# A change to a kernel

A Trainium2 kernel in Tile for eight cores. Each change is traced through the code before it is run; then its result is given, and at the end why.

## The inputs

From the reference program:

~~~python
D_MODEL = 1024
BATCH = 1
SEQ = 512
DEPTH = 2
HEAD_DIM = 64
MIX_WIDTH = D_MODEL
FOURIER_WIDTH = MIX_WIDTH // 2
N_HEADS = (MIX_WIDTH - FOURIER_WIDTH) // HEAD_DIM
N_KV_HEADS = 2
KV_GROUP = N_HEADS // N_KV_HEADS
WINDOW = 128
BLOCK = 128
ROPE_THETA = 10000.0
D_FF = 2816
CONV_WIDTH = 3
EPS = 1e-6
Q_COLS = N_HEADS * HEAD_DIM
KV_COLS = N_KV_HEADS * HEAD_DIM
IN_COLS = FOURIER_WIDTH + Q_COLS + 2 * KV_COLS
kernel_name = "hybrid_fourier_swa_convffn_encoder"
_drawn_inputs = setup_float32
def setup_float32(seed: int = 0) -> dict:
    key = jax.random.key(0)
    ks = jax.random.split(key, 16)
    f32 = jnp.float32
    res_scale = (2.0 * DEPTH) ** -0.5
    def nrm(k, shape, scale):
        return jax.random.normal(k, shape, f32) * scale
    return {
        "x": nrm(ks[0], (BATCH, SEQ, D_MODEL), 1.0),
        "norm1": 1.0 + nrm(ks[1], (DEPTH, D_MODEL), 0.02),
        "w_in": nrm(ks[2], (DEPTH, D_MODEL, IN_COLS), D_MODEL ** -0.5),
        "w_fourier": nrm(ks[3], (DEPTH, FOURIER_WIDTH, FOURIER_WIDTH), FOURIER_WIDTH ** -0.5),
        "b_fourier": nrm(ks[4], (DEPTH, FOURIER_WIDTH), 0.02),
        "q_norm": 1.0 + nrm(ks[5], (DEPTH, HEAD_DIM), 0.02),
        "k_norm": 1.0 + nrm(ks[6], (DEPTH, HEAD_DIM), 0.02),
        "sink": nrm(ks[7], (DEPTH, N_HEADS), 0.5),
        "g_fourier_out": 1.0 + nrm(ks[8], (DEPTH, FOURIER_WIDTH), 0.02),
        "g_attn_out": 1.0 + nrm(ks[9], (DEPTH, Q_COLS), 0.02),
        "w_o": nrm(ks[10], (DEPTH, MIX_WIDTH, D_MODEL), MIX_WIDTH ** -0.5 * res_scale),
        "norm2": 1.0 + nrm(ks[11], (DEPTH, D_MODEL), 0.02),
        "w_up": nrm(ks[12], (DEPTH, D_MODEL, 2 * D_FF), D_MODEL ** -0.5),
        "conv_w": nrm(ks[13], (DEPTH, CONV_WIDTH, 2 * D_FF), CONV_WIDTH ** -0.5),
        "conv_b": nrm(ks[14], (DEPTH, 2 * D_FF), 0.02),
        "w_down": nrm(ks[15], (DEPTH, D_FF, D_MODEL), D_FF ** -0.5 * res_scale),
    }
def setup_float32(seed=0):
    import zlib
    import numpy as np
    out = dict(_drawn_inputs(seed))
    spreads = {}
    factors = {'norm1': 3.169,
     'b_fourier': 3.3,
     'q_norm': 6.724,
     'k_norm': 7.362,
     'sink': 8.0,
     'g_fourier_out': 6.714,
     'g_attn_out': 5.834,
     'norm2': 5.515,
     'conv_b': 5.217}
    for name, (base, spread) in spreads.items():
        noise = np.random.default_rng([zlib.crc32(name.encode()), seed]).standard_normal(out[name].shape)
        drawn = base * np.exp(spread * noise) if base else spread * noise
        out[name] = __import__('jax').numpy.asarray(drawn.astype(out[name].dtype))
    for name, factor in factors.items():
        out[name] = (out[name] * factor).astype(out[name].dtype)
    return out
def setup_inputs():
    return {k: jnp.asarray(v).astype(jnp.bfloat16) for k, v in setup_float32(0).items()}
~~~

## The kernel

This version passes the check below. Parts that the changes do not touch are left out, as marked.

~~~python
import numpy as np
import ml_dtypes
import concourse.bass as bass
from concourse import mybir
from concourse.libnrt import PhysicalAddress
from concourse.replica_groups import get_dma_mask_from_physical, logical_to_physical_core_id
BF = mybir.dt.bfloat16
HF = mybir.dt.float16
F32 = mybir.dt.float32
I32 = mybir.dt.int32
ACTF = mybir.ActivationFunctionType
ALU = mybir.AluOpType
ALL = ("core_a", "core_b", "hbm")
GROUPS = [list(range(8))]
NEG = -60000.0
def input_shard_spec():
    return {"w_down": (None, ALL, None), "x": (None, ALL, None)}
def _tok(r, f):
    return 64 * r + f
def _consts():
    bf = ml_dtypes.bfloat16
    n = 512
    own = np.array([[_tok(r, f) for f in range(64)] for r in range(8)])
    gtok = np.array([[[_tok(r, 4 * p + g) for g in range(4)] for p in range(16)] for r in range(8)]).reshape(128, 4)
    idx = np.arange(n)
    ang = 2.0 * np.pi * ((idx[:, None] * idx[None, :]) % n) / n
    C = np.cos(ang) / np.sqrt(n)
    S = np.sin(ang) / np.sqrt(n)
# ... lines 29 to 35 left out
    inv = 1.0 / (10000.0 ** (np.arange(0, d, 2, dtype=np.float32) / d))
    a = own[:, None, :].astype(np.float32) * inv[None, :, None]
    cos = np.cos(a)
    sin = np.sin(a)
# ... lines 40 to 42 left out
    natural = own.reshape(-1)
    maskT = np.where(np.abs(own[:, :, None] - natural[None, None, :]) <= 128, 0.0, NEG)
    seld = np.zeros((128, 112), np.float32)
    for p in range(128):
# ... lines 47 to 54 left out
def kernel(tc, ins, outs):
    nc = tc.nc
    K = {k: nc.inline_tensor(v, name="cst_" + k) for k, v in _consts().items()}
    out = outs[0]
    from contextlib import ExitStack
    with ExitStack() as st:
        cp = st.enter_context(tc.sbuf_pool(name="const", bufs=1))
        wp = st.enter_context(tc.sbuf_pool(name="wts", bufs=1))
        ap = st.enter_context(tc.sbuf_pool(name="act", bufs=1))
        tp = st.enter_context(tc.sbuf_pool(name="tmp", bufs=1))
        tq = st.enter_context(tc.sbuf_pool(name="tmp2", bufs=2))
        pools = {t: st.enter_context(tc.psum_pool(name="ps" + t, bufs=n)) for t, n in (("a", 2), ("t", 4), ("b", 1), ("s", 1))}
        def ct(shape, dt, name):
            return cp.tile(shape, dt, name=name)
        dma = nc.sync.dma_start
        eye = ct([128, 128], BF, "eye")
        nc.gpsimd.memset(eye[:], 1.0)
        nc.gpsimd.affine_select(out=eye[:], in_=eye[:], compare_op=ALU.is_equal, fill=0.0, base=0,
                                pattern=[[-1, 128]], channel_multiplier=1)
        eye = eye[:]
# ... lines 75 to 78 left out
        for b_ in range(2):
            nc.gpsimd.tensor_copy(pv4[:, :, b_], ev[:, :, 1 - b_])
        nc.gpsimd.tensor_copy(dupm.rearrange("p (a b) -> p a b", a=2), eye[:, 0:64].unsqueeze(1).to_broadcast([128, 2, 64]))
        nc.gpsimd.tensor_copy(swpm.rearrange("p (a b) -> p a b", a=2), perm[:, 0:64].unsqueeze(1).to_broadcast([128, 2, 64]))
        nc.vector.memset(blk64, 0.0)
        for o in (slice(0, 64), slice(64, 128)):
            nc.vector.memset(blk64[o, o], 1.0 / 64)
        selw = ct([128, 136], HF, "selw")
# ... lines 87 to 91 left out
        cmat = ct([128, 4, 128], BF, "cmat")
        one1k, one512, one1, epsm = [cmat[:, i, :] for i in range(4)]
        hi = float(ml_dtypes.bfloat16(1e-6))
        for ap_, v in ((one1k, 1.0 / 1024), (epsm, 0.0), (epsm[0:1], hi), (epsm[32:33], 1e-6 - hi),
                       (one512, 1.0 / 512), (one1, 1.0)):
            nc.vector.memset(ap_, v)
# ... lines 98 to 106 left out
        prow = ct([128, 128], BF, "prow")
        nc.gpsimd.memset(prow[:], 0.0)
        W = [{}, {}]
        for l in range(2):
            W[l]["up"] = wp.tile([128, 8, 2, 352], BF, name=f"wup{l}")
            W[l]["dn"] = wp.tile([128, 3, 1024], BF, name=f"wdn{l}")
        def load_in(l, parts, us=(0, 4)):
            wi = ins["w_in"][l].rearrange("(k p) c -> p k c", p=128)
            res = []
            for nm in parts:
                lo, n = {"kv": (1024, 256), "u": (0, 512), "q": (512, 512)}[nm]
                if nm not in W[l]:
                    W[l][nm] = wp.tile([128, 8, n], BF, name="w" + nm)
                d = 8 if nm == "kv" else 4
                for c in (0,) if nm == "kv" else us:
                    res.append(dma(out=W[l][nm][:, c:c + d, :], in_=wi[:, c:c + d, lo:lo + n]))
            return res
        bfp = [ct([128, 512], BF, f"bfp{l}") for l in range(2)]
        for l in range(2):
            nc.gpsimd.memset(bfp[l][:], 0.0)
        def load_f(l):
            W[l]["f"] = wp.tile([128, 4, 512], BF, name="wf")
            return [dma(out=W[l]["f"][:, m:m + 2], in_=ins["w_fourier"][l].rearrange("(p m) c -> p m c", m=4)[:, m:m + 2])
                    for m in (0, 2)] + [dma(out=bfp[l][0:1, :], in_=ins["b_fourier"][l:l + 1, :])]
        def load_oa(l, hhs=(0, 1)):
            if "oa" not in W[l]:
                W[l]["oa"] = wp.tile([128, 4, 1024], BF, name="woa")
            return [dma(out=W[l]["oa"][64 * hh:64 * hh + 64],
                        in_=ins["w_o"][l, 512 + 256 * hh:768 + 256 * hh, :].rearrange("(i d) c -> d i c", d=64))
                    for hh in hhs]
        def load_of(l, es=(0, 1)):
            if "of" not in W[l]:
                W[l]["of"] = wp.tile([128, 4, 1024], BF, name="wof")
            return [dma(out=W[l]["of"][:, :, 512 * e:512 * e + 512],
                        in_=ins["w_o"][l, 0:512, 512 * e:512 * e + 512].rearrange("(k p) c -> p k c", p=128)) for e in es]
        def load_up(l, gvs=(0, 1), ks_=((0, 8),)):
            wu_ = ins["w_up"][l].rearrange("(k p) f -> p k f", p=128)
            return [dma(out=W[l]["up"][:, k0:k1, gv, :], in_=wu_[:, k0:k1, bass.ds(pid * 352 + 2816 * gv, 352)])
                    for gv in gvs for k0, k1 in ks_]
        def load_dn(l):
            wd_ = ins["w_down"][l]
            return [dma(out=W[l]["dn"][:, 0:2, :], in_=wd_[0:256, :].rearrange("(j p) c -> p j c", p=128)),
                    dma(out=W[l]["dn"][0:96, 2, :], in_=wd_[256:352, :])]
# ... lines 150 to 164 left out
        def load_mask(l):
            return [dma(out=kkt[o, l, hh, :], in_=K["maskT"][bass.ds(pid * 64, 64), :])
                    for hh, o in ((0, slice(64, 128)), (1, slice(0, 64)))]
# ... lines 168 to 171 left out
        def load_dft():
            r = [dma(out=seq[:, 0, 0:512], in_=K["seq"][bass.ds(pid * 128, 128), :])]
            r += [dma(out=dft[:].rearrange("p a b c -> p (a b c)"), in_=K["dft"][:, :])]
            return r + load_f(0)
        seld = ct([128, 112], BF, "seld")
        eyef = ct([128, 128], F32, "eyef")
        def load_rows():
            d_ = dma
            d_(out=prow[32:40, :], in_=ins["g_fourier_out"][:, :].rearrange("l (k p) -> (l k) p", p=128))
            for hh in range(2):
                d_(out=prow[40:48, 64 * hh:64 * hh + 64],
                   in_=ins["g_attn_out"][:, 256 * hh:256 * hh + 256].rearrange("l (i d) -> l i d", d=64))
            d_(out=prow2[:], in_=ins["norm2"][:, :].rearrange("l (k p) -> (l k) p", p=128))
        def load_rest():
            r = load_oa(0) + load_of(0)
            r.append(dma(out=crow[0:6], in_=ins["conv_w"][:, :, :].rearrange("l t (g c) -> (l t) g c", g=2)[:, :, bass.ds(pid * 352, 352)]))
            r.append(dma(out=crow[6:8], in_=ins["conv_b"][:, :].rearrange("l (g c) -> l g c", g=2)[:, :, bass.ds(pid * 352, 352)]))
            return r + load_up(0, (0,))
        ones64 = ct([128, 64], BF, "ones64")
# ... lines 191 to 193 left out
        def psum(shape, dt=F32, tag="a"):
            return pools[tag].tile(shape, dt, name="p" + tag, tag=tag)
        def warm(n, tag="t"):
            pw = psum([128, 512], F32, tag)
            for _ in range(n):
                nc.tensor.matmul(pw[:], eye, mats[:, 0:4, :], start=True, stop=True)
        def gate(d, on=None):
            tc.add_manual_dep(d.ins, (on or cc.last_trigger).ins.name,
                              mybir.DependencyInfo(mybir.DependencyClass.Sync, mybir.DependencyReason.DATA),
                              reason="bulk load after the send")
        def chain(ops):
            for a_, b_ in zip(ops, ops[1:]):
                tc.add_manual_dep(b_.ins, a_.ins.name, mybir.DependencyInfo(
                    mybir.DependencyClass.NoSync, mybir.DependencyReason.SCHED_ONLY), reason="order")
        st.enter_context(tc.manual_schedule(engines={mybir.EngineType.PE, mybir.EngineType.Activation, mybir.EngineType.Pool}))
        nc.scalar.activation(dum[:, 2:3], ones64[:, 0:1], ACTF.Abs_reciprocal_sqrt)
        xT = ap.tile([128, 8, 64], F32, name="xT0")
# ... lines 211 to 222 left out
        warm(2)
        nc.gpsimd.tensor_copy(bck[0:8].rearrange("p j (h c) -> p (j h) c", h=2),
                              eye[0:8, 0:8].unsqueeze(2).to_broadcast([8, 8, 64]))
        sinkf = ct([128, 8], F32, "sinkf")
# ... lines 227 to 229 left out
        ctab = ct([128, 2, 2, 2, 64], F32, "ctab")
        def params_qk(mid):
            parq = ct([64, 4], BF, "parq")
            pp_ = psum([64, 4], BF, "t")
            nc.tensor.transpose(pp_[:], prowq[:], eye[0:4, 0:4])
            nc.vector.tensor_copy(parq[:], pp_[:])
            mid()
            pq_ = psum([128, 2, 4], F32, "t")
            for a_ in range(2):
                nc.tensor.matmul(pq_[:, a_, :], (dupm, swpm)[a_][0:64, :], parq[:], start=True, stop=True)
            gq = ct([128, 2, 4], F32, "gq")
            nc.vector.tensor_copy(gq[:], pq_[:])
            for l in range(2):
                for qi in (1, 0):
                    for cs in range(2):
                        nc.gpsimd.tensor_scalar(ctab[:, l, qi, cs, :], rope[:, cs, :],
                                                gq[:, cs, 2 * qi + l:2 * qi + l + 1],
                                                0.125 if qi == 0 else 1.0, ALU.mult, ALU.mult)
        def params_sink():
            for i2 in range(2):
                hs = slice(64 * i2, 64 * i2 + 64)
                src = sinkb[hs].rearrange("p (c i) -> p i c", i=2)[:, i2]
                nc.gpsimd.tensor_copy(sinkf[hs], src)
                nc.gpsimd.tensor_scalar(nsink[hs], src, -1.0, None, ALU.mult)
        def params_rest():
            pp_ = psum([128, 128], BF, "t")
            nc.tensor.transpose(pp_[:], prow[:], eye)
            nc.vector.tensor_copy(par[:], pp_[:])
        par2 = ct([128, 16], F32, "par2")
        def params_norm2():
            pp_ = psum([128, 16], BF, "t")
            nc.tensor.transpose(pp_[:], prow2[:], eye[0:16, 0:16])
            nc.vector.tensor_copy(par2[:], pp_[:])
        def params_conv():
            pc_ = psum([128, 6, 8], BF, "t")
            for gv in range(2):
                for j in range(3):
                    sz = 128 if j < 2 else 96
                    nc.tensor.transpose(pc_[0:sz, 3 * gv + j, :], crow[:, gv, 128 * j:128 * j + sz], eye[0:8, 0:8])
            cv_, pv_ = [t_[:].rearrange("p (g j) c -> p g j c", g=2) for t_ in (cpar, pc_)]
            nc.scalar.copy(cv_[:, :, 0:2], pv_[:, :, 0:2])
            nc.scalar.copy(cv_[0:96, :, 2], pv_[0:96, :, 2])
        def newton(pss, out_dt, name):
            v = tp.tile([128, 64], F32, name="nv_" + name)
            y = tp.tile([128, 64], F32, name="ny_" + name)
            z = tp.tile([128, 64], out_dt, name="nz_" + name)
            t = tp.tile([128, 64], F32, name="nt_" + name)
            V = nc.vector
            V.tensor_scalar(y[:].bitcast(I32), pss.bitcast(I32), -0.5, 1597463007.0, ALU.mult, ALU.add)
            for it in range(2):
                V.tensor_tensor(t[:], y[:], y[:], ALU.mult)
                V.scalar_tensor_tensor(t[:], t[:], -0.5, pss, ALU.mult, ALU.mult)
                V.scalar_tensor_tensor((z if it else y)[:], t[:], 1.5, y[:], ALU.add, ALU.mult)
            return z
        def root(pss, out_dt, name):
            z = tp.tile([128, 64], out_dt, name="rz_" + name)
            nc.scalar.activation(z[:], pss, ACTF.Abs_reciprocal_sqrt)
            return z
        def norm(src, nk, ones, g, hname, rs_fn=root, nwarm=0, after=None, each=None, parts=None, pre=None, mid=None, psq=None, first=None):
            sq = tp.tile([128, nk, 64], BF, name="sq" + str(nk))
            xg = tp.tile([128, nk, 64], F32, name="xg" + str(nk))
            pss = psum([128, 64], F32, "s")
            nc.tensor.matmul(pss[:], epsm, ones64[:], start=True, stop=False)
            parts = parts or ([(0, 4)] if nk == 4 else [(0, 4), (4, 8)])
            for k0, k1 in parts:
                sl, hk = slice(k0, k1), k1 - k0
                nc.scalar.activation(sq[:, sl], psq[:] if psq and k0 else src[:, sl], ACTF.Square)
                xo_ = (nc.gpsimd if nk == 8 and not (psq and k0 == 0) else nc.vector).tensor_tensor(
                    xg[:, sl], src[:, sl], g[:, sl].unsqueeze(2).to_broadcast([128, hk, 64]), ALU.mult)
                if first:
                    chain([first, xo_])
                for k in range(k0, k1):
                    nc.tensor.matmul(pss[:], ones, sq[:, k, :], start=False, stop=(k1 == parts[-1][1] and k == k1 - 1))
            if pre:
                pre()
            if mid:
                mid()
            if nwarm:
                warm(nwarm)
            rs = rs_fn(pss[:], F32, "n")
            if after:
                after()
            h = ap.tile([128, nk, 64], HF, name=hname)
            hk = nk // 2
            for e in range(2):
                sl = slice(hk * e, hk * e + hk)
                nc.vector.tensor_tensor(h[:, sl], xg[:, sl], rs[:].unsqueeze(1).to_broadcast([128, hk, 64]), ALU.mult)
                if each:
                    each(e, h[:, sl])
            return h
        def dummy(f, col):
            nc.scalar.activation(dum[:, col:col + 1], ones64[:, 0:1], f)
        uvs = [ap.tile([64, 642], BF, name=f"uvs{l}") for l in range(2)]
        uvg = [ap.tile([128, 4, 642], BF, name=f"uvg{l}") for l in range(2)]
        ks = [ap.tile([128, 64], HF, name=f"ks{l}") for l in range(2)]
        hg = [ap.tile([128, 2, 8, 4, 64], BF, name=f"hg{l}") for l in range(2)]
        rsg = [ap.tile([128, 8, 64], F32, name=f"rsg{l}") for l in range(2)]
        dp = [ap.tile([128, 2048], BF, name=f"dp{e}") for e in range(2)]
        dg = [ap.tile([128, 2, 2048], BF, name=f"dg{l}") for l in range(2)]
        og = [dg[0][0:64].rearrange("p e c -> p (e c)"), hg[0][0:64].rearrange("p e r k c -> p (e r k c)")]
        oq = [o[:, 2048 * i:2048 * i + 2048].rearrange("p (r c) -> p r c", r=8) for o in og for i in range(2)]
        shared = [t for l in range(2) for t in (uvg[l][:], kk[l][0][0:64], kk[l][1][64:128], hg[l][:], rsg[l][:], dg[l][:])]
        cc = st.enter_context(tc.collective(replica_groups=GROUPS, shared_outs=shared, sems=20))
        semi = iter(cc.sems)
        def bcast(dst, src, prev=None, hold=False, **kw):
            s, inc, dsts = prev or (next(semi), 0, [])
            inc += cc.remote_dma_broadcast_einops(dst, src, remote_sem=s, **kw)
            dsts = dsts + [dst]
            if not hold:
                cc.wait_inc(s, inc, acquire=dsts)
            return s, inc, dsts
        for l in range(2):
            w = W[l]
            uv65 = uvs[l][:, 0:130].rearrange("t (h c) -> t h c", h=2)
            nc.gpsimd.memset(uv65[:, :, 64:65], 1.0)
            if l == 0:
                h = norm(xT[:], 8, one1k, par1[:, 0:8], "h1", nwarm=2, parts=[(4, 8), (0, 4)], psq=xps[1])
            else:
                h = ap.tile([128, 8, 64], BF, name="h1b")
                sq1 = tp.tile([128, 8, 64], BF, name="sq8")
                dv = []
                for i, (k0, k1) in enumerate(((0, 4), (4, 6), (6, 8))):
                    sl = slice(k0, k1)
                    dv += [xops[i], nc.vector.tensor_tensor(h[:, sl], xT[:, sl], par1[:, 8 + k0:8 + k1].unsqueeze(2)
                                                            .to_broadcast([128, k1 - k0, 64]), ALU.mult)]
                    nc.scalar.activation(sq1[:, sl], xT[:, sl], ACTF.Square)
                chain(dv)
                rs1 = tp.tile([128, 64], F32, name="rs1")
                rsc = tp.tile([64, 1], F32, name="rsc")
                def rms1():
                    pss = psum([128, 64], F32, "s")
                    nc.tensor.matmul(pss[:], epsm, ones64[:], start=True, stop=False)
                    for k in range(8):
                        nc.tensor.matmul(pss[:], one1k, sq1[:, k, :], start=False, stop=(k == 7))
                    nc.scalar.activation(rs1[:], pss[:], ACTF.Abs_reciprocal_sqrt)
                    psc = psum([64, 1], F32, "b")
                    nc.tensor.matmul(psc[:], ones64[:], epsm[:, 0:1], start=True, stop=False)
                    for k in range(8):
                        nc.tensor.matmul(psc[:], sq1[:, k, :], one1k[:, 0:1], start=False, stop=(k == 7))
                    nc.scalar.activation(rsc[:], psc[:], ACTF.Abs_reciprocal_sqrt)
            def tok_copy(dst, src):
                if l == 0:
                    return nc.scalar.copy(dst, src)
                return nc.scalar.activation(dst, src, ACTF.Copy, scale=rsc[:])
            sqi = {}
            def rotate(psx, n, qi, sumw):
                kb = tp.tile([128, n, 64], HF, name=f"kb{n}")
                sq = tp.tile([128, n, 64], HF, name=f"sqk{n}")
                if l == 0:
                    nc.scalar.copy(kb[:], psx[:])
                    nc.scalar.activation(sq[:], psx[:], ACTF.Square)
                else:
                    nc.vector.tensor_tensor(kb[:], psx[:], rs1[:].unsqueeze(1).to_broadcast([128, n, 64]), ALU.mult)
                    nc.scalar.activation(sq[:], kb[:], ACTF.Square)
                t1 = tp.tile([128, n, 64], F32, name=f"t1_{n}")
                t2 = tp.tile([128, n, 64], F32, name=f"t2_{n}")
                cb = [ctab[:, l, qi, cs, :].unsqueeze(1).to_broadcast([128, n, 64]) for cs in range(2)]
                nc.vector.tensor_tensor(t1[:], kb[:], cb[0], ALU.mult)
                def sums():
                    prot = psum([128, n, 64], F32, "t")
                    nc.tensor.matmul(prot[:].rearrange("p a b -> p (a b)"), perm, kb[:].rearrange("p a b -> p (a b)"),
                                     start=True, stop=True)
                    pss = psum([128, 64], F32, "s")
                    nc.tensor.matmul(pss[:], epsm, ones64[:], start=True, stop=False)
                    for i in range(n):
                        nc.tensor.matmul(pss[:], sumw(i), sq[:, i, :], start=False, stop=(i == n - 1))
                    nc.vector.tensor_tensor(t2[:], prot[:], cb[1], ALU.mult)
                    nc.vector.tensor_tensor(t1[:], t1[:], t2[:], ALU.add)
                    return pss
                return t1, sums
            psk = psum([128, 1, 64])
            for k in range(8):
                nc.tensor.matmul(psk[:, 0, :], w["kv"][:, k, 0:128], h[:, k, :], start=(k == 0), stop=(k == 7))
            if l:
                rms1()
            psv = psum([64, 2, 64], F32, "bt"[l])
            def v_proj():
                for k in range(8):
                    nc.tensor.matmul(psv[:].rearrange("t a b -> t (a b)"), h[:, k, :], w["kv"][:, k, 128:256],
                                     start=(k == 0), stop=(k == 7))
            if l == 0:
                for hh, o in ((0, slice(64, 128)), (1, slice(0, 64))):
                    nc.gpsimd.tensor_scalar(qq[o, hh], eye[o, o].unsqueeze(1).to_broadcast([64, 4, 64]), -NEG, None, ALU.mult)
                nc.gpsimd.tensor_copy(eyef[:], eye)
                params_qk(v_proj)
            tk, ksums = rotate(psk, 1, 1, lambda i: blk64)
            if l:
                xsp = [tp.tile([128, 8, 64], BF, name=f"uc{i}") for i in range(2)]
                nc.gpsimd.tensor_copy(xsp[0][:], xT[:])
                nc.gpsimd.tensor_tensor(xsp[1][:], xT[:], xsp[0][:], ALU.subtract)
            def k_chain():
                pssk = ksums()
                rk = root(pssk[:], F32, "k")
                sqi["k"] = nc.vector.tensor_tensor(ks[l][:], tk[:, 0, :], rk[:], ALU.mult)
                bk = None
                for hh in range(2):
                    hs = slice(64 * hh, 64 * hh + 64)
                    bk = bcast(kk[l][hh][hs, :].rearrange("p (r f) -> p r f", r=8), ks[l][hs, :], prev=bk, hold=(hh == 0),
                               repeat="R p f -> S p R f")
            def q_proj(mid=None):
                psq = psum([128, 4, 64])
                for i in range(4):
                    if i == 2 and mid:
                        mid()
                    for hh in range(2):
                        c0 = 256 * hh + 64 * i
                        for k in range(8):
                            nc.tensor.matmul(psq[64 * hh:64 * hh + 64, i, :], w["q"][:, k, c0:c0 + 64],
                                             h[:, k, :], start=(k == 0), stop=(k == 7))
                return rotate(psq, 4, 0, lambda i: selw[:, 8 - 2 * i:136 - 2 * i])
            def q_sums(qsums):
                pssq = qsums()
                rq = root(pssq[:], HF, "q")
                dummy(ACTF.Exp, 3)
                return rq
            def q_out(tq_, rq):
                pbk = psum([128, 4, 64], F32, "t")
                for i in range(4):
                    nc.tensor.matmul(pbk[:, i, :], bck[:, i, :], rq[:], start=True, stop=True)
                for hh in range(2):
                    hs = slice(64 * hh, 64 * hh + 64)
                    nc.vector.tensor_tensor(qq[hs, hh], tq_[hs], pbk[hs], ALU.mult)
            ui = []
            def u_proj(e, mid=None):
                psu = psum([64, 2, 128], F32, "bs"[e])
                for k in range(8):
                    if k == 4 and mid:
                        mid()
                    wu = w["ub"][:, k, 256 * e:256 * e + 256] if l else \
                        w["u"][:, k, :].rearrange("p (a b c) -> p b a c", a=2, b=2)[:, e]
                    nc.tensor.matmul(psu[:], h[:, k, :], wu, start=(k == 0), stop=(k == 7))
                if l:
                    tok_copy(uvs[l][:, 130 + 256 * e:386 + 256 * e], psu[:].rearrange("p a b -> p (a b)"))
                else:
                    uc = tp.tile([64, 2, 128], F32, name=f"uc{e}")
                    nc.scalar.copy(uc[:], psu[:])
                    nc.gpsimd.tensor_tensor(uvs[l][:, 130 + 256 * e:258 + 256 * e], uc[:, 0], uc[:, 1], ALU.add)
                    ui.append(nc.gpsimd.tensor_tensor(uvs[l][:, 258 + 256 * e:386 + 256 * e], uc[:, 0], uc[:, 1], ALU.subtract))
                cs_ = slice(0, 386) if e == 0 else slice(386, 642)
                bcast(uvg[l][:, :, cs_], uvs[l][:, cs_], repeat="R (p g) c -> S (R p) g c", sizes={"g": 4})
            if l == 0:
                k_chain()
                params_sink()
                nc.gpsimd.tensor_copy(selb_eye[:], eye)
                tok_copy(uv65[:, :, 0:64], psv[:])
                for d in load_dft():
                    gate(d, sqi["k"])
                load_rows()
                warm(1)
                tq_, qsums = q_proj()
                rq = q_sums(qsums)
                q_out(tq_, rq)
                u_proj(0)
            else:
                tq_, qsums = q_proj(k_chain)
                v_proj()
                tok_copy(uv65[:, :, 0:64], psv[:])
                rq = q_sums(qsums)
                u_proj(0, lambda: q_out(tq_, rq))
            def dft_seq(e):
                if e == 0:
                    psz.append(psum([128, 4, 128], F32, "b"))
                for c, uses in list(enumerate((((0, 0), (2, 0)), ((1, 2), (3, 0)), ((0, 0), (2, 2)), ((1, 1), (3, 1)))))[2 * e:2 * e + 2]:
                    for g in range(4):
                        tabs = (seq[:, 0, 128 * g:128 * g + 128], seq[:, :, 128 * g + 64:128 * g + 128],
                                seq[:, 1, 64 + 128 * g:192 + 128 * g])
                        for m, t_ in uses:
                            nc.tensor.matmul(psz[0][:, m, :], uvg[l][:, g, 130 + 128 * c:258 + 128 * c], tabs[t_],
                                             start=(c == 0 and g == 0 and m == 0), stop=(c == 3 and g == 3 and m == 3))
                if e:
                    for i in range(2):
                        z_ = (nc.vector.tensor_copy if l and i == 0 else nc.scalar.copy)(zt[:, 2 * i:2 * i + 2], psz[0][:, 2 * i:2 * i + 2])
                        if l and i == 0:
                            chain([z_, nm[4]])
            psz = []
            zt = tp.tile([128, 4, 128], HF, name="zt")
            def dft_feat():
                psf = psum([128, 4, 64], F32, "b")
                for m in range(4):
                    for cs in range(2):
                        nc.tensor.matmul(psf[:, m, :], dft[:, m, cs, :], zt[:, m, 64 * cs:64 * cs + 64],
                                         start=(cs == 0), stop=(cs == 1))
                fb = tp.tile([128, 4, 64], HF, name="fb")
                nc.vector.tensor_copy(fb[:], psf[:])
                return fb
            mx = tp.tile([128, 4], F32, name="mx")
            mf = tp.tile([128, 4], F32, name="mf")
            es = tp.tile([128, 4], F32, name="es")
            ps_ = tp.tile([128, 4], F32, name="psum_")
            den = tp.tile([128, 4], F32, name="den")
            pS, P, PT, nm = [], [], [], []
            def scores(ix):
                hh, p = ix // 2, ix % 2
                pS.append(psum([128, 512], F32, "aatt"[ix]))
                nc.tensor.matmul(pS[ix][:], qq[:, hh, 2 * p:2 * p + 2, :], kk[l][hh], start=True, stop=True)
                cs_ = slice(ix, ix + 1)
                nm.append([nc.vector.tensor_reduce(mx[:, cs_], pS[ix][:], mybir.AxisListType.X, ALU.max),
                           nc.vector.scalar_tensor_tensor(mf[:, cs_], mx[:, cs_], -1.0, nsink[:, 4 * l + ix:4 * l + ix + 1],
                                                          ALU.mult, ALU.min)])
            def expo(ix):
                P.append(tp.tile([128, 512], BF, name=f"P{ix % 3}"))
                nc.scalar.activation(P[ix][:], pS[ix][:], ACTF.Exp, bias=mf[:, ix:ix + 1], accum_out=ps_[:, ix:ix + 1])
            def turn(ix):
                pt_ = psum([128, 4, 128], BF, "t")
                for g in range(4):
                    nc.tensor.transpose(pt_[:, g, :], P[ix][:].rearrange("p (q g) -> p g q", g=4)[:, g], eye)
                PT.append(tp.tile([128, 4, 128], BF, name=f"PT{ix}"))
                nc.vector.tensor_copy(PT[ix][:], pt_[:])
            scores(0)
            scores(1)
            u_proj(1)
            if l == 1:
                for d in load_of(1, (1,)) + load_up(1, (1,)) + load_dn(1):
                    gate(d)
            if l == 0:
                for d in load_rest():
                    gate(d, ui[1])
                nc.scalar.activation(seq[:, 1, 64:576], seq[:, 0, 0:512], ACTF.Copy, scale=-1.0)
            scores(2)
            scores(3)
            chain([nm[0][0], nm[1][0], nm[0][1], nm[2][0], nm[1][1], nm[3][0], nm[2][1], nm[3][1]])
            dft_seq(0)
            for ix in range(4):
                expo(ix)
            nc.vector.tensor_tensor(es[:], sinkf[:, 4 * l:4 * l + 4], mf[:], ALU.add)
            nc.scalar.activation(es[:], es[:], ACTF.Exp)
            nm.append(nc.vector.tensor_tensor(den[:], ps_[:], es[:], ALU.add))
            nc.vector.reciprocal(den[:], den[:])
            turn(0)
            dft_seq(1)
            for ix in range(1, 4):
                turn(ix)
            dummy(ACTF.Abs_reciprocal_sqrt, 2)
            fb = dft_feat()
            if l == 0:
                params_rest()
                params_norm2()
            pY = psum([128, 2, 2, 65], F32, "a")
            for g in range(4):
                for hh in range(2):
                    for p in range(2):
                        nc.tensor.matmul(pY[:, p, hh, :], PT[2 * hh + p][:, g, :],
                                         uvg[l][:, g, 65 * hh:65 + 65 * hh],
                                         start=(g == 0 and hh == 0 and p == 0),
                                         stop=(g == 3 and hh == 1 and p == 1))
            psy = psum([128, 4, 64], F32, "b")
            for m in range(4):
                nc.tensor.matmul(psy[:, m, :], bfp[l][:, 128 * m:128 * m + 128], ones64[:], start=True, stop=False)
                for c in range(4):
                    nc.tensor.matmul(psy[:, m, :], w["f"][:, c, 128 * m:128 * m + 128], fb[:, c, :],
                                     start=False, stop=(c == 3))
            yq = tp.tile([128, 2, 2, 64], HF, name="yq")
            nc.vector.tensor_tensor(yq[:], pY[:, :, :, 0:64], den[:].rearrange("q (hh p) -> q p hh", p=2).unsqueeze(3).to_broadcast([128, 2, 2, 64]), ALU.mult)
            yas = []
            for c in range(2):
                ya = psum([128, 4, 64], HF, "t")
                for p in range(2):
                    nc.tensor.transpose(ya[:, 2 * p:2 * p + 2, :].rearrange("p a b -> p (a b)"),
                                        yq[:, p].rearrange("q h d -> q (h d)"), selb_eye[:])
                yas.append(ya)
            yan = ap.tile([128, 4, 64], HF, name="yan")
            yo = nc.vector.tensor_tensor(yan[:], yas[0][:], par[:, 40 + 4 * l:44 + 4 * l].unsqueeze(2).to_broadcast([128, 4, 64]),
                                    ALU.mult)
            sqa = tp.tile([128, 4, 64], BF, name="sqa")
            after_sq = lambda: nc.scalar.activation(sqa[:], yas[1][:], ACTF.Square)
            yfn = norm(psy[:], 4, one512, par[:, 32 + 4 * l:36 + 4 * l], "yfn", pre=after_sq, first=yo)
            pss = psum([128, 64], F32, "t")
            nc.tensor.matmul(pss[:], epsm, ones64[:], start=True, stop=False)
            for k in range(4):
                nc.tensor.matmul(pss[:], one512, sqa[:, k, :], start=False, stop=(k == 3))
            ra = root(pss[:], F32, "a")
            psf_ = {}
            for k0, k1 in ((0, 4), (4, 8)):
                pso = psf_[k0] = psum([128, k1 - k0, 64], F32, "t")
                if l == 0:
                    for k in range(k0, k1):
                        nc.tensor.matmul(pso[:, k - k0, :], xr[:, 128 * k:128 * k + 128], eye[0:64, 0:64],
                                         start=(k == k0), stop=False)
                else:
                    for i, xp in enumerate(xsp):
                        nc.tensor.matmul(pso[:], eye, xp[:, k0:k1], start=(i == 0), stop=False)
            x2 = ap.tile([128, 8, 64], F32, name="x2")
            ta = tp.tile([128, 8, 64], F32, name="ta")
            psa = []
            for e in range(2):
                pso = psum([128, 4, 64], F32, "a")
                for m in range(4):
                    for c in range(4):
                        m0 = 512 * e + 128 * m
                        nc.tensor.matmul(pso[:, m, :], w["oa"][:, c, m0:m0 + 128], yan[:, c, :],
                                         start=(c == 0), stop=(c == 3))
                psa.append(pso)
            for e in range(2):
                sl = slice(4 * e, 4 * e + 4)
                nc.vector.tensor_tensor(ta[:, sl], psa[e][:], ra[:].unsqueeze(1).to_broadcast([128, 4, 64]), ALU.mult)
            sq2 = tp.tile([128, 8, 64], BF, name="sq8")
            hx = ap.tile([128, 8, 64], BF, name="hx")
# ... lines 627 to 629 left out
            for e in range(2):
                sl = slice(4 * e, 4 * e + 4)
                pso = psf_[4 * e]
                for m in range(4):
                    for c in range(4):
                        m0 = 512 * e + 128 * m
                        nc.tensor.matmul(pso[:, m, :], w["of"][:, c, m0:m0 + 128], yfn[:, c, :],
                                         start=False, stop=(c == 3 and m == 3))
                dv.append(nc.vector.tensor_tensor(x2[:, sl], ta[:, sl], pso[:], ALU.add))
                dv.append(nc.vector.tensor_tensor(hx[:, sl], x2[:, sl], g2[:, sl].unsqueeze(2).to_broadcast([128, 4, 64]), ALU.mult))
                bcast(hg[l][:, e], hx[:, sl], repeat="R p k f -> S p R k f")
                if l == 0 and e == 0:
                    gate(load_up(0, (1,), ((0, 4),))[0], dv[-1])
                nc.scalar.activation(sq2[:, sl], x2[:, sl], ACTF.Square)
            chain(dv)
            nc.tensor.matmul(pss2[:], epsm, ones64[:], start=True, stop=False)
            for k in range(8):
                nc.tensor.matmul(pss2[:], one1k, sq2[:, k, :], start=False, stop=(k == 7))
            rs2 = tp.tile([128, 64], F32, name="rs2")
            rso = nc.scalar.activation(rs2[:], pss2[:], ACTF.Abs_reciprocal_sqrt)
            if l == 0:
                gate(load_up(0, (1,), ((4, 8),))[0], rso)
            bcast(rsg[l][:], rs2[:], repeat="R p f -> S p R f")
            dummy(ACTF.Silu, 0)
            if l == 0:
                params_conv()
                warm(3)
            if l == 0:
                for d in load_dn(0) + [dma(out=seld[:], in_=K["seld"][:, :])] + load_in(1, ["kv", "q", "u"]) + load_mask(1) + load_f(1) + load_up(1, (0,)):
                    gate(d)
            else:
                x2t = w["ub"][0:64].rearrange("p k c -> p (k c)").bitcast(F32)[:, 0:1024]
                for e in range(2):
                    pt_ = psum([64, 512], F32, "a")
# ... lines 664 to 669 left out
            def up(ti, e):
                j, gv = tiles[ti]
                sz = 128 if j < 2 else 96
                if e == 0:
                    pu[ti] = psum([128, 512], F32, "t")
                for k in range(4):
                    nc.tensor.matmul(pu[ti][0:sz, :], w["up"][:, 4 * e + k, gv, 128 * j:128 * j + sz], hv[:, e, k],
                                     start=(e == 0 and k == 0), stop=(e == 1 and k == 3))
            acts, cvs = [], {}
            dvo, fin = {}, []
            def conv(ti):
# ... lines 681 to 685 left out
                t = tq.tile([128, 512], HF, name="cv%d" % gv)[0:sz]
                ta_, tb_ = [tp.tile([128, 512], HF, name=n_ + str(ti % 2))[0:sz] for n_ in ("P", "PT")]
                V = nc.vector
# ... lines 689 to 699 left out
                def finish():
# ... lines 701 to 706 left out
                    at = tp.tile([128, 512], BF, name=f"at{j}")
# ... lines 708 to 713 left out
                if gv == 1:
                    sg = tp.tile([128, 512], HF, name=f"PT{2 + j % 2}")[0:sz]
# ... lines 716 to 730 left out
            def down(m, js):
                if js[0] == 0:
                    pds[m] = psum([128, 512], F32, "aabstttt"[m])
                for j in js:
                    sz = 128 if j < 2 else 96
                    ops = acts[j][0:sz, 128 * (m % 4):128 * (m % 4) + 128], w["dn"][0:sz, j, 512 * (m // 4):512 * (m // 4) + 512]
                    nc.tensor.matmul(pds[m][:], *ops, start=(j == 0), stop=(j == 2))
            if l == 0:
                W[1]["ub"] = wp.tile([128, 8, 512], HF, name="wub")
                def butterfly(eng, e, i, after=None):
                    o_ = eng.tensor_tensor(W[1]["ub"][:, :, 256 * e + 128 * i:256 * e + 128 * i + 128],
                                           W[1]["u"][:, :, 128 * e:128 * e + 128],
                                           W[1]["u"][:, :, 256 + 128 * e:384 + 128 * e], (ALU.add, ALU.subtract)[i])
                    if after:
                        gate(o_, after)
                butterfly(nc.gpsimd, 0, 0)
                butterfly(nc.vector, 0, 1, sqi['am'])
            def evac(m):
                dst = dp[m // 4][:, 512 * (m % 4):512 * (m % 4) + 512]
                return nc.vector.tensor_copy(dst, pds[m][:]) if m % 2 else nc.scalar.copy(dst, pds[m][:])
            held = {}
            def a2a(e, th=0):
                cs_ = slice(1024 * th, 1024 * th + 1024)
                held[e] = bcast(dg[l][:, e, cs_], dp[e][:, cs_], prev=held.get(e), hold=(th == 0),
                                rearrange="R (S a) c -> S (R a) c", sizes={"a": 16})
# ... lines 756 to 769 left out
            if l == 0:
                xT = ap.tile([128, 8, 64], F32, name="xT1")
# ... lines 772 to 785 left out
            xo = ap.tile([64, 1024], BF, name="xo")
# ... lines 787 to 813 left out
~~~

## The check

Each version is built for the chip and then run in the instruction-level simulator with its race detector on. The run must end, and the outputs must be finite and agree with the reference within bounds. A version can fail by a data race, a semaphore race, a deadlock, NaN or inf, wrong values, a read of memory that it has not written, or a refusal by the build. The simulator fills memory that was never written with NaN and refuses most reads of bytes that still belong to an earlier tile. Tile gives a tile its slot at its first write; tiles of one tag take their slots in the order in which the code first writes them, while other ready work may be reordered; a deadlock over slots is found when the kernel is built.

## Change 1, to the kernel above

~~~diff
--- before.py
+++ after.py
@@ -13,6 +13,7 @@
 ALL = ("core_a", "core_b", "hbm")
 GROUPS = [list(range(8))]
 NEG = -60000.0
+HS = (slice(0, 64), slice(64, 128))
 def input_shard_spec():
     return {"w_down": (None, ALL, None), "x": (None, ALL, None)}
 def _tok(r, f):
@@ -319,7 +320,7 @@
             return h
         def dummy(f, col):
             nc.scalar.activation(dum[:, col:col + 1], ones64[:, 0:1], f)
-        uvs = [ap.tile([64, 642], BF, name=f"uvs{l}") for l in range(2)]
+        uvs = [ap.tile([128, 321], BF, name=f"uvs{l}") for l in range(2)]
         uvg = [ap.tile([128, 4, 642], BF, name=f"uvg{l}") for l in range(2)]
         ks = [ap.tile([128, 64], HF, name=f"ks{l}") for l in range(2)]
         hg = [ap.tile([128, 2, 8, 4, 64], BF, name=f"hg{l}") for l in range(2)]
@@ -340,8 +341,7 @@
             return s, inc, dsts
         for l in range(2):
             w = W[l]
-            uv65 = uvs[l][:, 0:130].rearrange("t (h c) -> t h c", h=2)
-            nc.gpsimd.memset(uv65[:, :, 64:65], 1.0)
+            nc.gpsimd.memset(uvs[l][:, 64:65], 1.0)
             if l == 0:
                 h = norm(xT[:], 8, one1k, par1[:, 0:8], "h1", nwarm=2, parts=[(4, 8), (0, 4)], psq=xps[1])
             else:
@@ -355,17 +355,19 @@
                     nc.scalar.activation(sq1[:, sl], xT[:, sl], ACTF.Square)
                 chain(dv)
                 rs1 = tp.tile([128, 64], F32, name="rs1")
-                rsc = tp.tile([64, 1], F32, name="rsc")
+                rsc = tp.tile([128, 1], F32, name="rsc")
                 def rms1():
                     pss = psum([128, 64], F32, "s")
                     nc.tensor.matmul(pss[:], epsm, ones64[:], start=True, stop=False)
                     for k in range(8):
                         nc.tensor.matmul(pss[:], one1k, sq1[:, k, :], start=False, stop=(k == 7))
                     nc.scalar.activation(rs1[:], pss[:], ACTF.Abs_reciprocal_sqrt)
-                    psc = psum([64, 1], F32, "b")
-                    nc.tensor.matmul(psc[:], ones64[:], epsm[:, 0:1], start=True, stop=False)
+                    psc = psum([128, 1], F32, "b")
+                    for hs in HS:
+                        nc.tensor.matmul(psc[hs], ones64[:], epsm[:, 0:1], start=True, stop=False)
                     for k in range(8):
-                        nc.tensor.matmul(psc[:], sq1[:, k, :], one1k[:, 0:1], start=False, stop=(k == 7))
+                        for hs in HS:
+                            nc.tensor.matmul(psc[hs], sq1[:, k, :], one1k[:, 0:1], start=False, stop=(k == 7))
                     nc.scalar.activation(rsc[:], psc[:], ACTF.Abs_reciprocal_sqrt)
             def tok_copy(dst, src):
                 if l == 0:
@@ -402,11 +404,12 @@
                 nc.tensor.matmul(psk[:, 0, :], w["kv"][:, k, 0:128], h[:, k, :], start=(k == 0), stop=(k == 7))
             if l:
                 rms1()
-            psv = psum([64, 2, 64], F32, "bt"[l])
+            psv = psum([128, 64], F32, "st"[l])
             def v_proj():
                 for k in range(8):
-                    nc.tensor.matmul(psv[:].rearrange("t a b -> t (a b)"), h[:, k, :], w["kv"][:, k, 128:256],
-                                     start=(k == 0), stop=(k == 7))
+                    for hh, hs in enumerate(HS):
+                        nc.tensor.matmul(psv[hs], h[:, k, :], w["kv"][:, k, 128 + 64 * hh:192 + 64 * hh],
+                                         start=(k == 0), stop=(k == 7))
             if l == 0:
                 for hh, o in ((0, slice(64, 128)), (1, slice(0, 64))):
                     nc.gpsimd.tensor_scalar(qq[o, hh], eye[o, o].unsqueeze(1).to_broadcast([64, 4, 64]), -NEG, None, ALU.mult)
@@ -450,28 +453,29 @@
                     hs = slice(64 * hh, 64 * hh + 64)
                     nc.vector.tensor_tensor(qq[hs, hh], tq_[hs], pbk[hs], ALU.mult)
             ui = []
-            def u_proj(e, mid=None):
-                psu = psum([64, 2, 128], F32, "bs"[e])
+            def u_proj(mid=None):
+                psu = psum([128, 2, 128], F32, "b")
                 for k in range(8):
                     if k == 4 and mid:
                         mid()
-                    wu = w["ub"][:, k, 256 * e:256 * e + 256] if l else \
-                        w["u"][:, k, :].rearrange("p (a b c) -> p b a c", a=2, b=2)[:, e]
-                    nc.tensor.matmul(psu[:], h[:, k, :], wu, start=(k == 0), stop=(k == 7))
+                    for e, hs in enumerate(HS):
+                        wu = w["ub"][:, k, 256 * e:256 * e + 256] if l else \
+                            w["u"][:, k, :].rearrange("p (a b c) -> p b a c", a=2, b=2)[:, e]
+                        nc.tensor.matmul(psu[hs], h[:, k, :], wu, start=(k == 0), stop=(k == 7))
                 if l:
-                    tok_copy(uvs[l][:, 130 + 256 * e:386 + 256 * e], psu[:].rearrange("p a b -> p (a b)"))
+                    tok_copy(uvs[l][:, 65:321], psu[:].rearrange("p a b -> p (a b)"))
                 else:
-                    uc = tp.tile([64, 2, 128], F32, name=f"uc{e}")
+                    uc = tp.tile([128, 2, 128], F32, name="uc0")
                     nc.scalar.copy(uc[:], psu[:])
-                    nc.gpsimd.tensor_tensor(uvs[l][:, 130 + 256 * e:258 + 256 * e], uc[:, 0], uc[:, 1], ALU.add)
-                    ui.append(nc.gpsimd.tensor_tensor(uvs[l][:, 258 + 256 * e:386 + 256 * e], uc[:, 0], uc[:, 1], ALU.subtract))
-                cs_ = slice(0, 386) if e == 0 else slice(386, 642)
-                bcast(uvg[l][:, :, cs_], uvs[l][:, cs_], repeat="R (p g) c -> S (R p) g c", sizes={"g": 4})
+                    nc.gpsimd.tensor_tensor(uvs[l][:, 65:193], uc[:, 0], uc[:, 1], ALU.add)
+                    ui.append(nc.gpsimd.tensor_tensor(uvs[l][:, 193:321], uc[:, 0], uc[:, 1], ALU.subtract))
+                for e, hs in enumerate(HS):
+                    bcast(uvg[l][:, :, 321 * e:321 * e + 321], uvs[l][hs], repeat="R (p g) c -> S (R p) g c", sizes={"g": 4})
             if l == 0:
                 k_chain()
                 params_sink()
                 nc.gpsimd.tensor_copy(selb_eye[:], eye)
-                tok_copy(uv65[:, :, 0:64], psv[:])
+                tok_copy(uvs[l][:, 0:64], psv[:])
                 for d in load_dft():
                     gate(d, sqi["k"])
                 load_rows()
@@ -479,13 +483,13 @@
                 tq_, qsums = q_proj()
                 rq = q_sums(qsums)
                 q_out(tq_, rq)
-                u_proj(0)
+                u_proj()
             else:
                 tq_, qsums = q_proj(k_chain)
                 v_proj()
-                tok_copy(uv65[:, :, 0:64], psv[:])
+                tok_copy(uvs[l][:, 0:64], psv[:])
                 rq = q_sums(qsums)
-                u_proj(0, lambda: q_out(tq_, rq))
+                u_proj(lambda: q_out(tq_, rq))
             def dft_seq(e):
                 if e == 0:
                     psz.append(psum([128, 4, 128], F32, "b"))
@@ -494,7 +498,7 @@
                         tabs = (seq[:, 0, 128 * g:128 * g + 128], seq[:, :, 128 * g + 64:128 * g + 128],
                                 seq[:, 1, 64 + 128 * g:192 + 128 * g])
                         for m, t_ in uses:
-                            nc.tensor.matmul(psz[0][:, m, :], uvg[l][:, g, 130 + 128 * c:258 + 128 * c], tabs[t_],
+                            nc.tensor.matmul(psz[0][:, m, :], uvg[l][:, g, 65 + 321 * e + 128 * (c - 2 * e):193 + 321 * e + 128 * (c - 2 * e)], tabs[t_],
                                              start=(c == 0 and g == 0 and m == 0), stop=(c == 3 and g == 3 and m == 3))
                 if e:
                     for i in range(2):
@@ -535,18 +539,15 @@
                     nc.tensor.transpose(pt_[:, g, :], P[ix][:].rearrange("p (q g) -> p g q", g=4)[:, g], eye)
                 PT.append(tp.tile([128, 4, 128], BF, name=f"PT{ix}"))
                 nc.vector.tensor_copy(PT[ix][:], pt_[:])
-            scores(0)
-            scores(1)
-            u_proj(1)
+            for ix in range(4):
+                scores(ix)
             if l == 1:
                 for d in load_of(1, (1,)) + load_up(1, (1,)) + load_dn(1):
                     gate(d)
             if l == 0:
                 for d in load_rest():
-                    gate(d, ui[1])
+                    gate(d, ui[0])
                 nc.scalar.activation(seq[:, 1, 64:576], seq[:, 0, 0:512], ACTF.Copy, scale=-1.0)
-            scores(2)
-            scores(3)
             chain([nm[0][0], nm[1][0], nm[0][1], nm[2][0], nm[1][1], nm[3][0], nm[2][1], nm[3][1]])
             dft_seq(0)
             for ix in range(4):
@@ -569,7 +570,7 @@
                 for hh in range(2):
                     for p in range(2):
                         nc.tensor.matmul(pY[:, p, hh, :], PT[2 * hh + p][:, g, :],
-                                         uvg[l][:, g, 65 * hh:65 + 65 * hh],
+                                         uvg[l][:, g, 321 * hh:321 * hh + 65],
                                          start=(g == 0 and hh == 0 and p == 0),
                                          stop=(g == 3 and hh == 1 and p == 1))
             psy = psum([128, 4, 64], F32, "b")
~~~

### Trace

1. The hunks, in order.
- `HS`: a module constant, two partition slices.
- `uvs`: `[64, 642]` becomes `[128, 321]` bf16, two tiles.
- The ones column: `uv65` goes; memset of `uvs[l][:, 64:65]` on 128 partitions.
- `rsc` becomes `[128, 1]`; `psc`, tag "b", becomes `[128, 1]`, written in two halves.
- `psv`: `[64, 2, 64]` with tag `"bt"[l]` becomes `[128, 64]` with tag `"st"[l]`; `v_proj` issues two matmuls per k.
- `u_proj`: one call, `psu` `[128, 2, 128]` in tag "b"; `uc0` is `[128, 2, 128]`; two broadcasts at its end.
- The `tok_copy` targets become `uvs[l][:, 0:64]`; both `u_proj` calls lose `e`.
- `dft_seq` index: `65 + 321*e + 128*(c - 2*e)`.
- `scores(0..3)` in one loop, no `u_proj(1)`; the gate uses `ui[0]`.
- `pY` operand: `321*hh:321*hh+65`.

2. The ones column and the `uvs` layout. Per half, columns 0:64 hold v, 64 the one, 65:193 and 193:321 the u blocks; 1 + 64 + 256 = 321. Writers at l=0: memset at 64, `tok_copy` at 0:64, two Pool ops at 65:193 and 193:321. At l=1 one `tok_copy` fills 65:321. Every byte is written before the broadcast of `uvs[l][hs]`. Partitions 64..127 carry the same 64 tokens for the other half. Column 65 starts at byte 130, a multiple of the 2-byte element, which the Trainium skill's SBUF page takes as legal.

3. `psc` and `rsc`. For `hs` 0:64 and 64:128 the output is 64 partitions starting at 0 or 64. Both groups are open at once in the one bank, each with its own `start=True`. Does the second start clear the first's bits? The Trainium skill's PSUM page makes the cleared region the bank times the 32-partition quadrants written: quadrants 0,1 and 2,3. They are disjoint, so the first sum survives. `rsc` then holds the same token scale in both halves, as `tok_copy` with 128 partitions needs.

4. `v_proj` arithmetic. For k=0 hh=0 the columns are 128:192 into `psv[0:64]`, hh=1 uses 192:256 into `psv[64:128]`; k=3 accumulates; k=7 stops. Quadrants again differ, so each chain is whole. Values are right: half hh holds V head hh.

5. The slot for `psv` at l=0. `"st"[0]` is "s", and the pool dictionary has `("s", 1)`: a single slot. Who else uses "s" at l=0 around that time?
- `norm` at l=0: `pss = psum([128, 64], F32, "s")`, read by `rs_fn(pss[:], F32, "n")`, done before `psk` and `v_proj`. That slot comes free.
- `params_qk(v_proj)`: `mid()` runs `v_proj`, the first write to `psv`, which takes slot s.
- `tk, ksums = rotate(psk, 1, 1, lambda i: blk64)`: only ACT and Vector work before `sums` is called.
- `k_chain()`: `pssk = ksums()`, inside it `pss = psum([128, 64], F32, "s")` and `nc.tensor.matmul(pss[:], epsm, ones64[:], start=True, stop=False)`, the next first write in tag "s".

6. When is `psv` released? Its only reader at l=0 is `tok_copy(uvs[l][:, 0:64], psv[:])`, which is `nc.scalar.copy`. In the text of the l=0 branch it stands after `k_chain()`, `params_sink()` and the `selb_eye` copy. So `pss` of `ksums` needs that ACT copy to have run.

7. Can the ACT copy run before the K chain's ACT work? `st.enter_context(tc.manual_schedule(engines={... PE, ... Activation, ... Pool}))` puts PE, Activation and Pool in the written order. Inside `k_chain`, right after `ksums()`, stands `rk = root(pssk[:], F32, "k")`, an ACT `Abs_reciprocal_sqrt` that reads `pssk`. On ACT, the order is: `root(pssk)`, then `tok_copy`. The cycle is:
- PE's `epsm` matmul into `pss` waits for slot s, held by `psv`;
- slot s is released by `tok_copy` on ACT;
- `tok_copy` stands behind `root(pssk)` on ACT;
- `root(pssk)` reads the sums of that PE matmul.
Could another slot serve? Tag "s" has one. Could `psv` be first written later? `v_proj` is called by `mid()` in `params_qk`, ahead of `k_chain()` on PE's written order. Before the change `psv` was in "b" at l=0, a slot that the K chain does not ask for; `psu` of `u_proj(0)` asked for it only after `tok_copy`. The new tag closes a cycle that no timing can open.

8. `psv` at l=1 for comparison: tag "t", four slots. `q_proj(k_chain)` runs before `v_proj`, `tok_copy` follows it at once, and its ACT predecessors do not need the slot. `psc` in "b" is read by ACT before `psu` is first written. No cycle there.

9. `u_proj`. At l=0, `psu[hs]` for e=0 and e=1 sits in quadrants 0,1 and 2,3; 256 fp32 columns are 1024 bytes, inside a bank. `uc[:, 0] + uc[:, 1]` with `wu` in order (a, c) gives the sum block, then the difference. At l=1 `ub` columns 256e:256e+256 are sum, then difference, matching 65:321. The interleaved `mid` at k=4 writes "t" only. `uc0` is 128 × 1024 bytes at l=0; `xsp[0]` of the same name is 8·64·2 = 1024 bytes.

10. Broadcast destinations: 0:321 and 321:642 cover all of `uvg`. Two calls draw two semaphores per layer, as the two former `u_proj` calls did.

11. `dft_seq`: c=0 gives 65:193, c=1 gives 193:321, c=2 (e=1) gives 386:514, c=3 gives 514:642. These match sum and difference of halves 0 and 1. The `pY` operands 0:65 and 321:386 carry v plus the one.

12. The scores. Tags "a","a","t","t": the "a" slots of `psk` and `psq` are read by earlier ACT and Vector work, and the "t" tiles `prot` and `pbk` are consumed before. `psz` in "b" follows the reading of `psu`. `ui` has one entry, so `ui[0]` exists and is the last Pool write into `uvs[0]`. These close.

13. Ranking. Layout, indices and zero regions hold; the one fault is the slot cycle at l=0 between `psv` and the `pss` of `ksums`, certain on every schedule that keeps the ACT order as written. It is met when the scheduler allots slots, before any value is computed. The forecast is a deadlock found at the build.

Verdict before the run: it deadlocks (chance of passing: 4 in 100).

### Result

The version deadlocked.

~~~text
concourse.bass_interp.DeadlockException: Deadlock detected!
Tile ps_321 (needed by I-322, InstMatmult from kernel.py::395) is waiting for a slot of tag 's' of pool 'pss' (bufs=1); all of that tag's slots are held by ps_275.
If the tiles on a line above must be live at the same time, raise bufs= for their tag or give some of them another tag.
Core 0, ins I-323, InstMatmult from kernel.py::397 deadlocked waiting for instruction I-322, InstMatmult from kernel.py::395 to start in instruction I-323
Core 0, ins I-327, InstActivation from kernel.py::287 deadlocked waiting for instruction I-323, InstMatmult from kernel.py::397 to complete in instruction I-327
Core 0, ins I-328, InstTensorTensor from kernel.py::426 deadlocked waiting for instruction I-327, InstActivation from kernel.py::287 to complete in instruction I-328
Core 0, ins I-329, InstRemoteDMABroadcastHostgenTriggerAnt from kernel.py::337 deadlocked waiting for instruction I-328, InstTensorTensor from kernel.py::426 to complete in instruction I-329
Core 0, ins I-330, InstRemoteDMABroadcastHostgenTriggerAnt from kernel.py::337 deadlocked waiting for instruction I-328, InstTensorTensor from kernel.py::426 to complete in instruction I-330
Core 0, ins I-330, InstRemoteDMABroadcastHostgenTriggerAnt from kernel.py::337 deadlocked waiting for instruction I-329, InstRemoteDMABroadcastHostgenTriggerAnt from kernel.py::337 to start in instruction I-330
Core 0, ins I-331, InstRemoteWaitInc from kernel.py::340 deadlocked waiting for instruction I-330, InstRemoteDMABroadcastHostgenTriggerAnt from kernel.py::337 to complete in instruction I-331
Core 0, ins I-331, InstRemoteWaitInc from kernel.py::340 deadlocked waiting for instruction I-329, InstRemoteDMABroadcastHostgenTriggerAnt from kernel.py::337 to complete in instruction I-331
Core 0, ins I-332, InstTensorCopy from kernel.py::253 deadlocked waiting for instruction I-331, InstRemoteWaitInc from kernel.py::340 to star
~~~

## Trying a fix

Steps 5 to 7 found this cycle. Held tile `ps_275` is `psv`; waiting `ps_321` is the `pss` of `ksums`. I-322 (line 395) is its `epsm` matmul, and I-327 (line 287) is `root`, behind which `tok_copy` stands. A repair can move `psv` off "s" at l=0.

~~~diff
--- before.py
+++ after.py
@@ -405,5 +405,5 @@
             if l:
                 rms1()
-            psv = psum([128, 64], F32, "st"[l])
+            psv = psum([128, 64], F32, "bt"[l])
             def v_proj():
                 for k in range(8):
~~~

With `psv` in "b" at l=0, `ksums` finds "s" free after `norm`, and `psu` asks for "b" only after `tok_copy` has read `psv` on ACT. PSUM space is unchanged. Faults that the deadlock may have hidden are the two interleaved groups per bank, which lie in separate quadrants, and the broadcast parts of 642 bytes that meet at an address not a multiple of 4. Both look sound, so a pass is likely. Chance of passing: 86 in 100.

The patched version passed the check.

The pass confirms that the slot cycle is gone and that the forecast's two worries are harmless for the check; neither was run alone, and the patched version was not run on a chip. The patch cures the fault. It gives up only the move of `psv` to "s" at l=0. Writing the l=0 `tok_copy` ahead of `k_chain()` would likewise free the slot in time and keep "s"; no run tried that.

## Why change 1 failed

The deciding rule is that a tag with one buffer gives its slot to the next tile only after the last reader of the tile that holds it, and that reader must not depend on work which needs the slot. It comes from the pool sizes, `tc.manual_schedule` and the build's message. Before the change `"bt"[l]` gave `psv` tag "b" at l=0, which the K chain never asks for.

On a chip. The build stops while the instructions are being ordered, so no program exists and nothing reaches a chip.

The trace in hindsight. The forecast was right, and by the true cause. Steps 5 to 7 decided it.

Step 9 is false in one phrase: "writes "t" only". `q_out`, the `mid` there, writes `pbk` in "t" and also `qq` in SBUF through `nc.vector.tensor_tensor`. The verdict does not rest on that phrase, though `scores` reads `qq` later.

The patched version keeps the layout, the two-half groups of `psc`, `psv` and `psu`, the broadcasts and the single `u_proj`. Its pass bears out, for the check, what steps 2 to 4 and 8 to 12 conclude about them.

To carry over. When a change moves a PSUM tile to another tag with one buffer, find the tiles first written in that tag just before it and just after it. For each pair, check that no reader of the earlier tile waits, through its data or through the order kept on an engine, for work that needs the later one.
